# Two-layer hybrid model: latent attention, linear scans, Fourier mixing, gated feed-forward

A Trainium2 kernel in raw Bass, and a series of changes to it. Each change is traced through the code, then its result is given.

The kernel keeps all its SBUF data in one tensor `ar`, carved by `alloc` and rewound through `top[0]` between phases, and accumulates matmuls in eight PSUM banks handed out by `Banks`. Weights stream through three `ring` slots: `fetch` makes the sync engine wait for the token in `released` and then starts the load, and `Loader` serves tiles of 128 output columns two to a slot. The tensor engine multiplies, the vector and scalar engines evacuate and normalise, and the GpSimd queue issues the other loads and stores. Each compute instruction, or the last of a group of matmuls or transposes, increments its engine's semaphore, consumers wait on the returned tokens, and `barrier()` makes all five engines wait for the last token of each compute engine and for every DMA started by `dma`.

## The inputs

The reference program's inputs, by name, type and shape:

~~~text
x: float32 [1, 1024, 1024]
c: float32 [1, 1024]
ctx: float32 [1, 256, 1024]
c_ctx: float32 [1024]
w_mod: float32 [1, 1024, 6144]
b_mod: float32 [1, 6144]
norm1_g: float32 [1, 1024]
norm2_g: float32 [1, 1024]
w_in: float32 [1, 1024, 2752]
q_norm_g: float32 [1, 256]
w_uq: float32 [1, 256, 768]
kv_norm_g: float32 [1, 128]
w_ukv: float32 [1, 128, 1024]
lb_param: float32 [1, 2, 512]
hg_norm_g: float32 [1, 256]
w_fourier: float32 [1, 256, 256]
w_out: float32 [1, 1024, 1024]
w_gate_up: float32 [1, 1024, 5632]
w_down: float32 [1, 2816, 1024]
final_norm_g: float32 [1024]
mem_2: float32 [1, 256, 1024]
rel_bias_2: float32 [32, 6]
mix_norm_g_2: float32 [1, 1024]
w_in_2: float32 [1, 1024, 2176]
w_in_vres_2: float32 [0, 1024, 16]
attn_q_norm_2: float32 [1, 64]
attn_k_norm_2: float32 [1, 64]
attn_sinks_2: float32 [1, 6]
rwkv_mu_2: float32 [1, 1280]
rwkv_mu_vres_2: float32 [0, 16]
rwkv_w0_2: float32 [1, 384]
rwkv_w2_2: float32 [1, 32, 384]
rwkv_a0_2: float32 [1, 384]
rwkv_a2_2: float32 [1, 32, 384]
rwkv_v0_2: float32 [0, 384]
rwkv_v2_2: float32 [0, 16, 384]
rwkv_g2_2: float32 [1, 64, 384]
rwkv_k_k_2: float32 [1, 384]
rwkv_k_a_2: float32 [1, 384]
rwkv_r_k_2: float32 [1, 6, 64]
rwkv_ln_w_2: float32 [1, 384]
rwkv_ln_b_2: float32 [1, 384]
mem_norm_g_2: float32 [1, 1024]
w_mem_kv_2: float32 [1, 1024, 512]
mem_q_norm_2: float32 [1, 64]
mem_k_norm_2: float32 [1, 64]
w_out_2: float32 [1, 1024, 1024]
ffn_norm_g_2: float32 [1, 1024]
w_up_2: float32 [1, 1024, 5632]
conv_w_2: float32 [1, 3, 5632]
conv_b_2: float32 [1, 5632]
w_down_2: float32 [1, 2816, 1024]
~~~

## The kernel

This version passes the check below. Parts that the changes do not touch are left out, as marked.

~~~python
import math
from contextlib import ExitStack
import concourse.bass as bass
from concourse import mybir
F32 = mybir.dt.float32
I32 = mybir.dt.int32
ALU = mybir.AluOpType
ACT = mybir.ActivationFunctionType
AX = mybir.AxisListType.X
T = 1024
TC = 256
TT = T + TC
SLOT = 2816
NSLOT = 3
VECS = {}
def vec_layout(names):
    at = 0
    for name, n in names:
        VECS[name] = (at, n)
        at += n
    return at
VEC_NAMES = [
# ... lines 23 to 27 left out
NVEC = vec_layout(VEC_NAMES)
class Engine:
    def __init__(self, eng, sem):
        self.eng, self.sem, self.n, self.seen = eng, sem, 0, {}
    def wait(self, *toks):
        for tok in toks:
            if tok is None:
                continue
            if isinstance(tok, list):
                self.wait(*tok)
                continue
            sem, val = tok
            if self.seen.get(id(sem), 0) < val:
                self.seen[id(sem)] = val
                self.eng.wait_ge(sem, val)
    def __call__(self, ins):
        self.n += 1
        ins.then_inc(self.sem, 1)
        return (self.sem, self.n)
    def last(self):
        return (self.sem, self.n) if self.n else None
class Banks:
    def __init__(self, ps, freed, groups):
        self.ps, self.freed, self.groups, self.i = ps, freed, groups, 0
    def take(self, pe):
        b, n = self.groups[self.i % len(self.groups)]
        self.i += 1
        for k in range(b, b + n):
            pe.wait(self.freed[k])
        return b, self.ps[:, b * 512:(b + n) * 512]
    def free(self, b, n, *toks):
        for k in range(b, b + n):
            self.freed[k] = list(toks)
def build(nc, D):
    ctx = ExitStack()
    with ctx:
        ar = ctx.enter_context(nc.sbuf_tensor("ar", [128, 53100], F32))
        ps = ctx.enter_context(nc.psum_tensor("ps", [128, 4096], F32))
        def sem(name):
            return ctx.enter_context(nc.semaphore(name))
        V = Engine(nc.vector, sem("s_v"))
        A = Engine(nc.scalar, sem("s_a"))
        P = Engine(nc.tensor, sem("s_p"))
        G = Engine(nc.gpsimd, sem("s_g"))
        S = Engine(nc.sync, sem("s_s"))
        freed = [None] * 8
# ... lines 74 to 76 left out
        def alloc(n):
            a = top[0]
            top[0] += n
            assert top[0] <= 53100, top[0]
            return ar[:, a:a + n]
        vec = alloc(NVEC)
        IDN = alloc(128)
        ONE = alloc(128)
        BLK = alloc(128)
        small = alloc(256)
        ring = [alloc(SLOT) for _ in range(NSLOT)]
        ring_sem = [sem(f"s_w{i}") for i in range(NSLOT)]
        released = []
        def v(name, i=0, rows=slice(0, 128)):
            return vec[rows, VECS[name][0] + i:VECS[name][0] + i + 1]
        dma_sems = [[sem(f"s_d{i}"), 0] for i in range(24)]
        dma_at = [0]
        def dma(q, out, in_, *after):
            s = dma_sems[dma_at[0] % len(dma_sems)]
            dma_at[0] += 1
            if s[1]:
                q.wait((s[0], s[1]))
            q.wait(*after)
            q.eng.dma_start(out, in_).then_inc(s[0], 16)
            s[1] += 16
            return (s[0], s[1])
        def fetch(src):
            i = len(released)
            n = src.shape[1]
            if i >= NSLOT:
                assert released[i - NSLOT] is not None
                S.wait(released[i - NSLOT])
            nc.sync.dma_start(ring[i % NSLOT][:, 0:n], src).then_inc(ring_sem[i % NSLOT], 16)
            released.append(None)
            return i, ring[i % NSLOT][:, 0:n], (ring_sem[i % NSLOT], 16 * (i // NSLOT + 1))
        def release(i, tok):
            released[i] = tok
        def barrier():
            toks = [x.last() for x in (V, A, P, G)] + [(s[0], s[1]) for s in dma_sems if s[1]]
            for x in (V, A, P, G, S):
                x.wait(toks)
            return toks
        def mm_group(out, pairs, start=True, stop=True):
            for n, (lhs, rhs) in enumerate(pairs):
                ins = nc.tensor.matmul(out, lhs, rhs, start=start and n == 0, stop=stop and n == len(pairs) - 1)
            return ins
        t_c = [dma(G, vec, D["vecs"]), dma(G, ar[:, NVEC:NVEC + 384], D["cst"])]
        for x in (V, A, P):
            x.wait(t_c)
        def split_blocks(n):
            return [(a, min(512, n - a)) for a in range(0, n, 512)]
        def rstd_all(dst, srcs, cols, scale, eps, sq, ones, after, func=None):
            done = []
            sq_read = [None, None]
            blocks = split_blocks(cols)
            held = [B8.take(P) for _ in blocks]
            for k, src in enumerate(srcs):
                A.wait(after, sq_read[k % 2])
                t_sq = A(nc.scalar.activation(sq[k % 2][:, 0:cols], src, ACT.Square))
                P.wait(t_sq)
                for (a, n), (b, o) in zip(blocks, held):
                    ins = nc.tensor.matmul(o[:, 0:n], ones, sq[k % 2][:, a:a + n],
                                           start=(k == 0), stop=(k == len(srcs) - 1), skip_group_check=True)
                sq_read[k % 2] = P(ins)
            for (a, n), (b, o) in zip(blocks, held):
                A.wait(sq_read[(len(srcs) - 1) % 2])
                t1 = A(nc.scalar.activation(dst[:, a:a + n], o[:, 0:n], ACT.Ln, bias=eps, scale=scale))
                B8.free(b, 1, t1)
                A.wait(t1)
                done.append(A(nc.scalar.activation(dst[:, a:a + n], dst[:, a:a + n], ACT.Exp, scale=-0.5)))
            return done
        def project(w, nk, src, cols, t_in, evac):
            P.wait(t_in)
            last = None
            for a, n in split_blocks(cols):
                b, o = B8.take(P)
                last = P(mm_group(o[:, 0:n], [(w[:, k * 128:(k + 1) * 128], src(k, a, n)) for k in range(nk)]))
                B8.free(b, 1, evac(a, n, o[:, 0:n], last))
            return last
        eps = v("eps")
        mod = alloc(96)
        mix = alloc(8192)
        h_base = top[0]
        ft = h_base + 8192
        hx = ar[:, h_base:ft]
        hxt = [hx[:, k * 1024:(k + 1) * 1024] for k in range(8)]
        def normed(tiles, cols, r, gain, shift, t_r):
            out = []
            for k, x in enumerate(tiles):
                V.wait(t_r)
                t = V(nc.vector.scalar_tensor_tensor(x, x, gain(k), r[:, 0:cols], ALU.mult, ALU.mult))
                if shift is not None:
                    A.wait(t)
                    t = A(nc.scalar.activation(x, x, ACT.Identity, bias=shift(k)))
                out.append(t)
            return out
        class Loader:
            def __init__(self, src, n):
                self.src, self.n, self.i = src, n, 0
            def next(self):
                if self.i % 2 == 0:
                    self.slot, self.w, self.t = fetch(self.src[self.i // 2])
                j = self.i % 2
                self.i += 1
                return self.w[:, j * 1024:(j + 1) * 1024], self.t
            def used(self, tok):
                if self.i % 2 == 0 or self.i == self.n:
                    release(self.slot, tok)
        copies = [0]
        def copy(out, in_, *after):
            copies[0] += 1
            if copies[0] % 2:
                A.wait(*after)
                return A(nc.scalar.activation(out, in_, ACT.Copy))
            V.wait(*after)
            return V(nc.vector.tensor_copy(out, in_))
        def block_tail(w_out, xsrc, gate, save, gain, shift):
            top[0] = h_base
            alloc(8192)
            sq = [alloc(1024), alloc(1024)]
            rb = alloc(1024)
            t_x = [dma(G, hx[:, 2048 * i:2048 * i + 2048].rearrange("p (k t) -> p k t", k=2),
                       xsrc[256 * i:256 * i + 256, :].rearrange("(k p) t -> p k t", p=128)) for i in range(4)]
            WO = Loader(w_out, 8)
            tr = []
            for m in range(8):
                w, t_w = WO.next()
                def evac(a, n, o, t):
                    V.wait(t, t_x[m // 2])
                    x = hxt[m][:, a:a + n]
                    if gate is None:
                        tr.append(V(nc.vector.tensor_tensor(x, o, x, ALU.add)))
                    else:
                        tr.append(V(nc.vector.scalar_tensor_tensor(x, o, gate(m), x, ALU.mult, ALU.add)))
                    return tr[-1]
                WO.used(project(w, 8, lambda k, a, n: mix[:, k * 1024 + a:k * 1024 + a + n], 1024, t_w, evac))
            t_s = dma(G, save.rearrange("(k p) t -> p k t", p=128), hx.rearrange("p (k t) -> p k t", k=8), tr)
            t_r = rstd_all(rb, hxt, 1024, 1.0 / 1024, eps, sq, ONE, tr)
            V.wait(t_s)
            t_h = normed(hxt, 1024, rb, gain, shift, [t_r])
            return t_h, t_s
# ... lines 218 to 225 left out
                def evac(a, n, o, t):
                    V.wait(t, t_x[m // 2])
                    x = hxt[m][:, a:a + n]
                    if gate is None:
                        tr.append(V(nc.vector.tensor_tensor(x, o, x, ALU.add)))
                    else:
                        tr.append(V(nc.vector.scalar_tensor_tensor(x, o, gate(m), x, ALU.mult, ALU.add)))
                    return tr[-1]
# ... lines 234 to 238 left out
        def modulation(m0, m1):
            b, o = B8.take(P)
            for m in range(m0, m1, 2):
                i, w, t_w = fetch(D["w_mod"][m // 2])
                P.wait(t_w, t_cs)
                for j in range(2):
                    c = 2 * (m + j)
                    t = P(mm_group(o[:, c:c + 2],
                                   [(w[:, (j * 8 + k) * 128:(j * 8 + k + 1) * 128], cs[:, 2 * k:2 * k + 2])
                                    for k in range(8)]))
                release(i, t)
            V.wait(t)
            o3 = o[:, 2 * m0:2 * m1].rearrange("p (m c) -> p m c", c=2)
            bm = vec[:, VECS["bmod"][0] + m0:VECS["bmod"][0] + m1].rearrange("p (m c) -> p m c", c=1)
            t = V(nc.vector.tensor_tensor(mod[:, 2 * m0:2 * m1].rearrange("p (m c) -> p m c", c=2), o3,
                                          bm.to_broadcast([128, m1 - m0, 2]), ALU.add))
            B8.free(b, 1, t)
            return t
        def mcol(part, k, c=0):
            i = 2 * (8 * part + k) + c
            return mod[:, i:i + 1]
# ... lines 260 to 272 left out
        hct = [hc[:, k * 256:(k + 1) * 256] for k in range(8)]
        t_x = [dma(G, h[:, 2048 * i:2048 * i + 2048].rearrange("p (k t) -> p k t", k=2),
                   D["xT"][256 * i:256 * i + 256, :].rearrange("(k p) t -> p k t", p=128)) for i in range(4)]
        t_x.append(dma(G, hc.rearrange("p (k t) -> p k t", k=8),
                       D["ctxT"].rearrange("(k p) t -> p k t", p=128)))
        sq = [alloc(1024), alloc(1024)]
        rb = alloc(1024)
        rc = alloc(256)
        t_r = rstd_all(rb, ht, 1024, 1.0 / 1024, eps, sq, ONE, t_x)
        t_h = normed(ht, 1024, rb, lambda k: gx[:, k:k + 1], lambda k: mcol(0, k), [t_r, t_gx])
        t_rc = rstd_all(rc, hct, 256, 1.0 / 1024, eps, sq, ONE, t_x)
        t_h += normed(hct, 256, rc, lambda k: gc[:, k:k + 1], lambda k: mcol(0, k, 1), [t_rc, t_gx])
        P.wait(t_h)
        barrier()
        top[0] = work
        def hsrc(k, a, n):
            return ht[k][:, a:a + n] if a < 1024 else hct[k][:, a - 1024:a - 1024 + n]
        WI = Loader(D["w_in"], 20)
        cq = mix[:, 4096:6144]
        cosb = mix[:, 6144:7168]
        sinb = mix[:, 7168:8192]
        ckv = alloc(1280)
        kpe = alloc(1280)
        rb = alloc(1280)
        vt = alloc(5120)
        sq = [vt[:, 0:1280], vt[:, 1280:2560]]
        t_rope = [dma(G, cosb, D["rope"][0]), dma(G, sinb, D["rope"][1])]
        tq = []
        for m in range(2):
            w, t_w = WI.next()
            WI.used(project(w, 8, hsrc, 1024, t_w,
                            lambda a, n, o, t: tq.append(copy(cq[:, m * 1024 + a:m * 1024 + a + n], o, t)) or tq[-1]))
        w, t_w = WI.next()
        tk = []
        WI.used(project(w, 8, hsrc, TT, t_w, lambda a, n, o, t: tk.append(copy(ckv[:, a:a + n], o, t)) or tk[-1]))
        w, t_w = WI.next()
        tp = []
        def rope_first(dst):
            def evac(a, n, o, t):
                if a >= 1024:
                    tp.append(copy(dst[:, a:a + n], o, t))
                else:
                    V.wait(t, t_rope)
                    tp.append(V(nc.vector.tensor_tensor(dst[:, a:a + n], o, cosb[:, a:a + n], ALU.mult)))
                return tp[-1]
            return evac
        def rope_second(dst, tmp):
            def evac(a, n, o, t):
                V.wait(t, t_rope, tp)
                t1 = V(nc.vector.tensor_tensor(tmp[:, a:a + n], o, sinb[:, a:a + n], ALU.mult))
                V.wait(t1)
                tp.append(V(nc.vector.tensor_tensor(dst[:, a:a + n], dst[:, a:a + n], tmp[:, a:a + n], ALU.add)))
                return t1
            return evac
        WI.used(project(w, 8, hsrc, TT, t_w, rope_first(kpe)))
        w, t_w = WI.next()
        WI.next()
        WI.used(project(w, 8, hsrc, 1024, t_w, rope_second(kpe, rb)))
        t_kpe = list(tp)
        t_r = rstd_all(rb, [cq[:, 0:1024], cq[:, 1024:2048]], 1024, 1.0 / 256, eps, sq, ONE, [tq, tp])
        t_cq = normed([cq[:, 0:1024], cq[:, 1024:2048]], 1024, rb, lambda k: v("gq", k), None, [t_r])
        A.wait(t_cq)
        t_r = rstd_all(rb, [ckv], TT, 1.0 / 128, eps, sq, ONE, [tk, t_cq])
        t_ckv = normed([ckv], TT, rb, lambda k: v("gkv", k), None, [t_r])
        qn = alloc(4096)
        qpe = alloc(2048)
        kn = alloc(5120)
        i, w, t_w = fetch(D["w_uq"])
        P.wait(t_w, t_cq)
# ... lines 342 to 365 left out
        P.wait(t_qk, t_kpe)
        barrier()
        SC = Banks(ps, freed, [(0, 3), (3, 3)])
        OT = Banks(ps, freed, [(6, 1), (7, 1)])
        Pb = [mix[:, 6144:7424], ckv]
        Tb = [rb, cq[:, 0:1280]]
        st = alloc(64)
# ... lines 373 to 398 left out
        def values(u):
            hh, qb = units[u]
            P.wait(sc_done[u])
            A.wait(tb_free[u % 2])
            V.wait(tb_free[u % 2])
            tt = []
            for a, n in split_blocks(TT):
                b, o = OT.take(P)
                for j in range(0, n, 128):
                    ins = nc.tensor.transpose(o[:, j:j + 128], Pb[u % 2][:, a + j:a + j + 128], IDN)
                t = P(ins)
                tt.append(copy(Tb[u % 2][:, a:a + n], o[:, 0:n], t))
                OT.free(b, 1, tt[-1])
            p_free[u % 2] = t
            b, o = OT.take(P)
            P.wait(tt)
            t = P(mm_group(o[:, 0:128], [(vt[:, c * 512 + hh * 128:c * 512 + hh * 128 + 128],
                                          Tb[u % 2][:, c * 128:c * 128 + 128]) for c in range(10)]))
            tb_free[u % 2] = t
            t = copy(mix[:, hh * 1024 + qb * 128:hh * 1024 + qb * 128 + 128], o[:, 0:128], t)
            OT.free(b, 1, t)
            return t
        scores(0)
        for u in range(1, 32):
            scores(u)
            values(u - 1)
        values(31)
        barrier()
        top[0] = work
        masks = alloc(14 * 128).bitcast(I32)
        rst = alloc(TT)
        t_mk = [dma(G, masks, D["hmask"]), dma(G, rst, D["rst128"])]
        it = alloc(10 * 256)
        O = mix[:, 6144:8192]
        i, w, t_w = fetch(D["w_i"])
        P.wait(t_w)
        for c in range(10):
            b, o = B8.take(P)
            t = P(mm_group(o[:, 0:256], [(hsrc(k, c * 128, 128), w[:, k * 256:k * 256 + 256]) for k in range(8)]))
            t_i = copy(it[:, c * 256:c * 256 + 256], o[:, 0:256], t)
            B8.free(b, 1, t_i)
        release(i, t)
        P.wait(V.last(), A.last())
        q = alloc(1024)
        z = alloc(TT)
# ... lines 444 to 447 left out
        X = [alloc(1024), alloc(1024)]
# ... lines 449 to 451 left out
        Qh = [alloc(1024), alloc(1024)]
        St = [mix[:, 4096:4608], mix[:, 4608:5120]]
        tot = small[:, 64:84]
        KV = Banks(ps, freed, [(0, 2)])
        H8 = Banks(ps, freed, [(b, 1) for b in range(2, 8)])
        def blk(x, L):
            return x[:, 0:1024].rearrange("p (n two l) -> p n two l", two=2, l=L)
        for hh in range(4):
            barrier()
            w, t_w = WI.next()
            tz = []
            def silu_q(a, n, o, t):
                A.wait(t)
                tz.append(A(nc.scalar.activation(q[:, a:a + n], o, ACT.Silu)))
                return tz[-1]
            WI.used(project(w, 8, hsrc, 1024, t_w, silu_q))
            t_q = list(tz)
            for d in range(2):
                w, t_w = WI.next()
                V.wait(P.last())
                A.wait(P.last(), V.last())
                V.wait(A.last())
                tz = []
                WI.used(project(w, 8, hsrc, TT, t_w,
                                lambda a, n, o, t: tz.append(copy(z[:, a:a + n], o, t)) or tz[-1]))
                A.wait(tz)
# ... lines 478 to 537 left out
                for lv in range(8):
                    L = 64 >> (lv - 1) if lv else 0
# ... lines 540 to 581 left out
            b, o = H8.take(P)
            P.wait(t_sc, V.last())
            for c in range(8):
                iv = it[:, c * 256 + hh * 64:c * 256 + hh * 64 + 64]
# ... lines 586 to 594 left out
            H8.free(b, 1, t_o)
        barrier()
        o3 = O.rearrange("p (n v) -> p n v", v=64)
        top[0] = work
# ... lines 599 to 613 left out
        def silu_g(m):
            def evac(a, n, o, t):
                A.wait(t)
                tz.append(A(nc.scalar.activation(zg[:, m * 1024 + a:m * 1024 + a + n], o, ACT.Silu)))
                return tz[-1]
            return evac
        for m in range(2):
            w, t_w = WI.next()
            WI.used(project(w, 8, hsrc, 1024, t_w, silu_g(m)))
        P.wait(t_on)
        for m in range(2):
            for half in range(2):
                b, o = B8.take(P)
                for j in range(4):
                    c = half * 4 + j
                    ins = nc.tensor.transpose(o[:, j * 128:j * 128 + 128],
                                              O[:, c * 256 + m * 128:c * 256 + m * 128 + 128], IDN)
                t = P(ins)
                V.wait(t, tz)
                a = m * 1024 + half * 512
                t = V(nc.vector.scalar_tensor_tensor(mix[:, 4096 + a:4096 + a + 512], o, v("ghg", m),
                                                     zg[:, a:a + 512], ALU.mult, ALU.mult))
                B8.free(b, 1, t)
        barrier()
        top[0] = work
        fn = alloc(2048)
        cs_t = [alloc(4096), alloc(4096)]
        Y = alloc(4096)
        Z = alloc(2048)
        fmat = alloc(256)
        wf = alloc(512)
        t_f = [dma(G, fmat, D["fmat"]), dma(G, wf, D["w_f"])]
        i, w, t_w = fetch(D["w_fn"])
        P.wait(t_w)
        t_fn = []
        for c in range(8):
            b, o = B8.take(P)
            t = P(mm_group(o[:, 0:256], [(hsrc(k, c * 128, 128), w[:, k * 256:k * 256 + 256]) for k in range(8)]))
            t_fn.append(copy(fn[:, c * 256:c * 256 + 256], o[:, 0:256], t))
            B8.free(b, 1, t_fn[-1])
        release(i, t)
# ... lines 655 to 657 left out
        for j in range(4):
            tab = cs_t[j % 2]
            t_d = dma(G, tab, D["dft"][j], t_free[j % 2])
            P.wait(t_d)
            for m in range(2):
                b, o = B8.take(P)
                t = P(mm_group(o, [(fn[:, c * 256 + m * 128:c * 256 + m * 128 + 128], tab[:, c * 512:c * 512 + 512])
                                   for c in range(8)]))
                t_y.append(copy(Y[:, (2 * (j // 2) + m) * 1024 + (j % 2) * 512:][:, 0:512], o, t))
# ... lines 667 to 672 left out
                b, o = B8.take(P)
                t = P(mm_group(o, [(fmat[:, 0:128], Y[:, m * 1024 + a:m * 1024 + a + 512]),
                                   (fmat[:, 128:256], Y[:, (2 + m) * 1024 + a:(2 + m) * 1024 + a + 512])]))
                t_z.append(copy(Z[:, m * 1024 + a:m * 1024 + a + 512], o, t))
                B8.free(b, 1, t_z[-1])
        P.wait(t_z)
        t_mix = []
        for m in range(2):
            t = project(wf[:, m * 256:m * 256 + 256], 2, lambda k, a, n: Z[:, k * 1024 + a:k * 1024 + a + n], 1024, None,
                        lambda a, n, o, t: t_mix.append(copy(mix[:, 6144 + m * 1024 + a:6144 + m * 1024 + a + n], o, t))
                        or t_mix[-1])
        barrier()
        modulation(16, 48)
        barrier()
        top[0] = h_base
        V.wait(V.last())
        sc2 = mod[:, 64:80].rearrange("p (m c) -> p c m", c=2)
        t_g2 = V(nc.vector.scalar_tensor_tensor(g2, sc2[:, 0, :], 1.0,
                                                vec[:, VECS["g2"][0]:VECS["g2"][0] + 8], ALU.add, ALU.mult))
        V.wait(t_g2)
        t_h, t_s = block_tail(D["w_out"], D["xT"], lambda m: mcol(2, m), D["x1"],
                                       lambda k: g2[:, k:k + 1], lambda k: mcol(3, k))
        P.wait(t_h)
        top[0] = ft
        barrier()
        rest = alloc(14 * 1024)
        act = [mix[:, k * 1024:(k + 1) * 1024] for k in range(8)] + [rest[:, k * 1024:(k + 1) * 1024] for k in range(14)]
        stage = [alloc(1024), alloc(1024)]
        t_act = []
# ... lines 702 to 708 left out
            def ev_gate(a, n, o, t):
                A.wait(t, s_free[m % 2])
                tg.append(A(nc.scalar.activation(sg[:, a:a + n], o, ACT.Silu)))
                return tg[-1]
            def ev_up(a, n, o, t):
                V.wait(t, tg)
                t_act.append(V(nc.vector.tensor_tensor(dst[:, a:a + n], o, sg[:, a:a + n], ALU.mult)))
                return t_act[-1]
            hs = lambda k, a, n: hxt[k][:, a:a + n]
            project(w[:, 0:1024], 8, hs, 1024, t_w, ev_gate)
            release(i, project(w[:, 1024:2048], 8, hs, 1024, t_w, ev_up))
            s_free[m % 2] = t_act[-1]
        tr = down(act, t_act, D["w_dn"], D["x1"], t_s, lambda m: mcol(5, m))
        barrier()
        top[0] = ft
        sq = [alloc(1024), alloc(1024)]
        rb = alloc(1024)
        t_r = rstd_all(rb, hxt, 1024, 1.0 / 1024, eps, sq, ONE, tr)
        t_h = normed(hxt, 1024, rb, lambda k: v("gfin", k), None, [t_r])
        t_s = dma(G, D["x2"].rearrange("(k p) t -> p k t", p=128), hx.rearrange("p (k t) -> p k t", k=8), t_h)
        t_r = rstd_all(rb, hxt, 1024, 1.0 / 1024, eps, sq, ONE, t_h)
        V.wait(t_s)
        t_h = normed(hxt, 1024, rb, lambda k: v("mixg", k), None, [t_r])
        P.wait(t_h)
        barrier()
        top[0] = ft
        ohr = alloc(384)
        relb = alloc(6)
        bst = alloc(2304)
        t_o = [dma(G, ohr[0:33, :], D["onehot"]), dma(G, relb[0:33, :], D["relb"])]
        P.wait(t_o)
        tb = []
        for hh in range(6):
# ... lines 742 to 745 left out
            B8.free(b, 1, tb[-1])
        t_b = dma(G, D["skew"].rearrange("h (q m) -> q h m", m=384), bst.rearrange("p (h m) -> p h m", h=6), tb)
        barrier()
        top[0] = ft
        bias = alloc(1536)
        sink = alloc(6)
        t_bias = [dma(G, bias.rearrange("p (h j) -> p h j", h=6),
                      D["skew"][:, 127:127 + 128 * 383].rearrange("h (q m) -> q h m", m=383)[:, :, 0:256], t_b),
                  dma(G, sink, D["sink"])]
        W2 = Loader(D["w_in2"], 17)
        memx = alloc(2048)
        mt = [memx[:, k * 256:(k + 1) * 256] for k in range(8)]
        sq = [alloc(1024), alloc(1024)]
        rb = alloc(1024)
        t_x = dma(G, memx.rearrange("p (k t) -> p k t", k=8), D["memT"].rearrange("(k p) t -> p k t", p=128))
        t_r = rstd_all(rb, mt, 256, 1.0 / 1024, eps, sq, ONE, t_x)
        t_mh = normed(mt, 256, rb, lambda k: v("memg", k), None, [t_r])
# ... lines 763 to 780 left out
        release(i, t)
        def head_norm(x, cols, gain, after):
            A.wait(V.last())
            t_r = rstd_all(rb, [x], cols, 1.0 / 64, eps, sq, BLK, after)
            return normed([x], cols, rb, lambda k: gain, None, [t_r])
# ... lines 786 to 810 left out
        SC = Banks(ps, freed, [(0, 3), (3, 3)])
        OT = Banks(ps, freed, [(6, 1), (7, 1)])
# ... lines 813 to 822 left out
        def win_scores(u):
# ... lines 824 to 870 left out
            ready[u] = V(nc.vector.tensor_tensor(pb, pb, rs.rearrange("p (h j) -> p h j", j=1)
                                                 .to_broadcast([128, nh, n]), ALU.mult))
        def shape(u):
            if u < 8:
                return 6, qa, [(0, 128 if u == 0 else 256)], u
            return 4, qm, [(0, 256)], u - 8
        def key(u, hh, r):
            if u < 8:
                a = max(0, (u - 1) * 128)
                return kd[r, (hh // 3) * 1024 + a:(hh // 3) * 1024 + (u + 1) * 128]
            return mk[r, (hh // 2) * 256:(hh // 2) * 256 + 256]
        def win_values(u):
            nh, x, keys, rows = shape(u)
            n = keys[0][1]
            P.wait(ready[u])
            A.wait(tb_free[u % 2])
            V.wait(tb_free[u % 2])
            blocks = [(hh, kb) for hh in range(nh) for kb in range(2) if n == 256 or kb == 1]
            tt = []
            for g0 in range(0, len(blocks), 4):
                b, o = OT.take(P)
                part = blocks[g0:g0 + 4]
                for j, (hh, kb) in enumerate(part):
                    ins = nc.tensor.transpose(o[:, j * 128:j * 128 + 128],
                                              Pb[u % 2][:, hh * 256 + kb * 128:hh * 256 + kb * 128 + 128], IDN)
                t = P(ins)
                w_ = len(part) * 128
                tt.append(copy(Tb[u % 2][:, g0 * 128:g0 * 128 + w_], o[:, 0:w_], t))
                OT.free(b, 1, tt[-1])
            p_free[u % 2] = t
            b, o = OT.take(P)
            P.wait(tt)
            for hh in range(nh):
                mine = [j for j, bb in enumerate(blocks) if bb[0] == hh]
                pr = []
                for j in mine:
                    kb = blocks[j][1]
                    if u < 8:
                        c = u - 1 + kb
                        vv = va[:, c * 128 + (hh // 3) * 64:][:, 0:64]
                    else:
                        vv = mv[:, kb * 256 + hh * 64:][:, 0:64]
                    pr.append((vv, Tb[u % 2][:, j * 128:j * 128 + 128]))
                r = slice(64 * (hh % 2), 64 * (hh % 2) + 64)
                ins = mm_group(o[r, (hh // 2) * 128:(hh // 2) * 128 + 128], pr)
            t = P(ins)
            tb_free[u % 2] = t
            m0 = 0 if u < 8 else 6144
            dst = mix[:, m0:m0 + (nh // 2) * 1024].rearrange("p (h t) -> p h t", t=1024)[:, :, rows * 128:rows * 128 + 128]
            t = copy(dst, o[:, 0:(nh // 2) * 128].rearrange("p (h t) -> p h t", t=128), t)
            OT.free(b, 1, t)
        win_scores(0)
        for u in range(1, 16):
            win_scores(u)
            win_values(u - 1)
        win_values(15)
        barrier()
        top[0] = ft
        raw = [alloc(1024) for _ in range(10)]
        omu = small[:, 40:50]
        oka = small[:, 50:53]
        muc = vec[:, VECS["mu"][0]:VECS["mu"][0] + 10]
        V(nc.vector.tensor_scalar(omu, muc, -1.0, 1.0, ALU.mult, ALU.add))
        t_mu = V(nc.vector.tensor_scalar(oka, vec[:, VECS["ka"][0]:VECS["ka"][0] + 3], -1.0, 1.0, ALU.mult, ALU.add))
        order = [9] + [g3 * 3 + p for p in range(3) for g3 in range(3)]
        t_raw = []
        for n_, m in enumerate(order):
            w, t_w = W2.next()
            b, o = B2.take(P)
            P.wait(t_w)
# ... lines 941 to 950 left out
            t_raw.append(t2)
        barrier()
        after_raw = top[0]
        top[0] = h_base
        lw = alloc(384)
        rmask = alloc(9 * 128)
        rst64 = alloc(1024)
        t_l = [dma(G, lw, D["lora"]), dma(G, rmask, D["rmask"]), dma(G, rst64, D["rst64"])]
        M_SU, M_IU, M_LO = [rmask[:, j * 128:j * 128 + 128] for j in range(3)]
        M_UP = {1 << j: rmask[:, (3 + j) * 128:(4 + j) * 128] for j in range(6)}
# ... lines 961 to 966 left out
        UW = alloc(2048)
        MT = alloc(1024)
        NN = alloc(1024)
        SS = alloc(1024)
        assert top[0] <= ft
        top[0] = after_raw
        sg = alloc(1024)
# ... lines 974 to 984 left out
        def bc4(m, rows=slice(0, 128), n=4, w_=128):
            return m[rows].rearrange("p (c t) -> p c t", c=1).to_broadcast([m[rows].shape[0], n, w_])
        def th(x, w_=128):
            return x.rearrange("p (c t) -> p c t", t=w_)
        for p in range(3):
# ... lines 990 to 1071 left out
            AT, AM, TT_, TN = aa[:, 0:512], aa[:, 512:1024], cc[:, 0:512], cc[:, 512:1024]
            AK, Yp, PP = e1[:, 0:512], e1[:, 512:1024], e2[:, 0:256]
            V.wait(A.last())
            A.wait(V.last())
            t_grp = []
            for j in range(2):
                R = slice(64 * j, 64 * j + 64)
                for qd in range(2):
# ... lines 1080 to 1082 left out
                    def quad(f):
                        b, o = B8.take(P)
                        for n_, b_ in enumerate(bs):
                            ins = f(o[:, n_ * 128:n_ * 128 + 128], n_, b_)
                        return b, o, P(ins)
                    def mat(x, y):
                        return quad(lambda o_, n_, b_: nc.tensor.matmul(o_, x[R, cs_(b_)], y[R, cs_(b_)],
                                                                        start=True, stop=True))
                    def masked(dst, m, bo, *after):
                        b, o, t = bo
                        V.wait(t, *after)
                        t1 = V(nc.vector.tensor_tensor(th(dst), th(o), bc4(m), ALU.mult))
                        B8.free(b, 1, t1)
                        return t1
                    V.wait(P.last())
                    A.wait(P.last())
                    t_at = masked(AT, M_SU, mat(Bh, Ah))
                    t_tn = masked(TN, M_LO, mat(Ah, Bh))
# ... lines 1101 to 1108 left out
                    for Lv in (2, 4, 8, 16, 32):
# ... lines 1110 to 1123 left out
                        for (b, o, t), dst in res:
                            A.wait(P.last())
                            t1 = A(nc.scalar.activation(dst, o, ACT.Copy))
                            B8.free(b, 1, t1)
# ... lines 1128 to 1184 left out
            for c in range(1, 15):
                b, o = B8.take(P)
                P.wait(t_s, t_grp)
                for j in range(2):
                    R = slice(64 * j, 64 * j + 64)
# ... lines 1190 to 1199 left out
            for qd in range(2):
                b, o = B8.take(P)
                for j in range(2):
                    R = slice(64 * j, 64 * j + 64)
# ... lines 1204 to 1223 left out
                V.wait(t)
                t1 = V(nc.vector.scalar_tensor_tensor(ya, o, -1.0 / 64, ya, ALU.mult, ALU.add))
                B8.free(b, 1, t1)
            A.wait(t1)
            t_r = rstd_all(e1, [y], 1024, 1.0 / 64, v("geps"), [cc, cc], BLK, t1)
            V.wait(t_r)
            t1 = V(nc.vector.scalar_tensor_tensor(y, y, v("lnw", p), e1, ALU.mult, ALU.mult))
            V.wait(t1)
            t1 = V(nc.vector.scalar_tensor_tensor(y, y, v("lnb", p), bonus, ALU.add, ALU.add))
            V.wait(t1)
            t_mix = V(nc.vector.tensor_tensor(bonus, y, gg, ALU.mult))
        barrier()
        t_h, t_s = block_tail(D["w_out2"], D["x2"], None, D["x3"], lambda k: v("ffg", k), None)
        P.wait(t_h)
        barrier()
        top[0] = ft
        rest = alloc(14 * 1024)
        act = [mix[:, k * 1024:(k + 1) * 1024] for k in range(8)] + [rest[:, k * 1024:(k + 1) * 1024] for k in range(14)]
        stage = [alloc(1024), alloc(1024)]
        t_act = []
        hs = lambda k, a, n: hxt[k][:, a:a + n]
        s_free = [None, None]
        for m in range(22):
            i, w, t_w = fetch(D["w_up"][m])
            P.wait(t_w)
            dst = act[m]
            x = stage[m % 2]
            for half, acc in ((0, x), (1, dst)):
# ... lines 1252 to 1256 left out
                t = P(ins)
                A.wait(t, s_free[m % 2] if half == 0 else None)
                t1 = A(nc.scalar.activation(acc, o, ACT.Identity, bias=v("cb", mm), scale=v("cw", 88 + mm)))
                V.wait(t1)
# ... lines 1261 to 1274 left out
        for i in range(4):
            dma(G, D["out"][256 * i:256 * i + 256, :].rearrange("(k p) t -> p k t", p=128),
                hx[:, 2048 * i:2048 * i + 2048].rearrange("p (k t) -> p k t", k=2), tr)
        barrier()
def weights(np, w, cols=None):
    if cols is not None:
        w = w[:, cols]
    K, M = w.shape
    return np.ascontiguousarray(w.reshape(K // 128, 128, M // 128, 128).transpose(2, 1, 0, 3)).reshape(M // 128, 128, K)
def pairs(np, t):
    n, p, w = t.shape
    return np.ascontiguousarray(t.reshape(n // 2, 2, p, w).transpose(0, 2, 1, 3)).reshape(n // 2, p, 2 * w)
def wide(np, w):
    K, M = w.shape
    return np.ascontiguousarray(w.reshape(K // 128, 128, M).transpose(1, 0, 2)).reshape(128, K // 128 * M)
def layout(x):
# ... lines 1291 to 1293 left out
    def col(t):
        return np.ascontiguousarray(t.reshape(-1, 128).T)
# ... lines 1296 to 1299 left out
    V = {
# ... lines 1301 to 1314 left out
        "cb": col(a["conv_b_2"][0]),
    }
    m["vecs"] = np.concatenate([V[n] for n, _ in VEC_NAMES], 1)
    i = np.arange(128)
    eye = np.eye(128, dtype=f)
    blk = (i[:, None] // 64 == i[None] // 64).astype(f)
    m["cst"] = np.concatenate([eye, np.ones((128, 128), f), blk], 1)
    m["w_mod"] = pairs(np, weights(np, a["w_mod"][0]))
    w = a["w_in"][0]
    swap = np.arange(64) ^ 16
    kr = 384 + np.arange(64)
    r = np.arange
    cols = [r(384), kr, kr, kr[swap], kr[swap], kr, kr]
    for hh in range(4):
        cols += [448 + hh * 128 + r(128), 960 + hh * 128 + r(128), 1472 + hh * 128 + r(128)]
    cols += [2240 + r(256)]
    wi = weights(np, w, np.concatenate(cols))
    wi = np.concatenate([wi, wi[:1]]) if wi.shape[0] % 2 else wi
    m["w_in"] = pairs(np, wi)
    m["w_i"] = wide(np, w[:, 1984:2240])
    m["w_fn"] = wide(np, w[:, 2496:2752])
    hd = r(4) * 192
    pe = [hd[k] + 128 + r(64) for k in range(4)]
    cols = np.concatenate([hd[k] + r(128) for k in range(4)] + pe + [p[swap] for p in pe])
    m["w_uq"] = weights(np, a["w_uq"][0], cols).transpose(1, 0, 2).reshape(128, 2048)
    cols = np.concatenate([k * 256 + r(128) for k in range(4)] + [k * 256 + 128 + r(128) for k in range(4)])
    m["w_ukv"] = a["w_ukv"][0][:, cols]
    rows = np.repeat(np.arange(16, dtype=f), 64)
    colp = np.tile(np.arange(64, dtype=f), 16)
# ... lines 1344 to 1346 left out
    m["rope"] = np.stack([np.tile(np.cos(ang).T, (2, 1)), np.tile((np.sin(ang) * sgn).T, (2, 1))]).astype(f)
    hm = []
    for d in range(2):
        for lv in range(1, 8):
            Lh = 64 >> (lv - 1)
            k = (i[:, None] // (2 * Lh) == i[None] // (2 * Lh)) & (i[:, None] % (2 * Lh) < Lh) & (i[None] % (2 * Lh) >= Lh)
            hm.append(k if d == 0 else k.T)
    m["hmask"] = np.concatenate(hm, 1).astype(np.int32)
    m["rst128"] = np.tile((r(TT) % 128 != 0).astype(f), (128, 1))
# ... lines 1356 to 1370 left out
    w = a["w_in_2"][0]
    cols = [r(384), 384 + r(64), 384 + r(64), 448 + r(64), 448 + r(64), 1920 + r(256), 640 + 1152 + r(128)]
    for p in range(3):
        cols += [640 + g3 * 384 + p * 128 + r(128) for g3 in range(3)]
    wi = weights(np, w, np.concatenate(cols))
    m["w_in2"] = pairs(np, np.concatenate([wi, wi[:1]]) if wi.shape[0] % 2 else wi)
    m["w_va"] = wide(np, w[:, 512:640])
    wm = a["w_mem_kv_2"][0]
# ... lines 1379 to 1389 left out
    m["lora"] = np.concatenate([a["rwkv_w2_2"][0], a["rwkv_a2_2"][0], a["rwkv_g2_2"][0]], 0)
    same = i[:, None] // 64 == i[None] // 64
    rm = [same & (i[:, None] < i[None]), same & (i[:, None] <= i[None])]
    up = [(i[:, None] // (2 * L) == i[None] // (2 * L)) & (i[:, None] % (2 * L) < L) & (i[None] % (2 * L) >= L)
          for L in (1, 2, 4, 8, 16, 32)]
    m["rmask"] = np.concatenate(rm + [up[0].T] + up, 1).astype(f)
    m["rst64"] = np.tile((r(1024) % 64 != 0).astype(f), (128, 1))
    m["w_out2"] = pairs(np, weights(np, a["w_out_2"][0]))
    gu = weights(np, a["w_up_2"][0])
    m["w_up"] = np.concatenate([gu[:22], gu[22:]], 2)
    m["w_dn2"] = weights(np, a["w_down_2"][0])
    return {k: np.ascontiguousarray(t) for k, t in m.items()}
def kernel(**inputs):
    import numpy as np
    import concourse.bacc as bacc
    from concourse.bass_utils import run_bass_kernel_spmd as run
    nc = bacc.Bacc("TRN2", target_bir_lowering=False, num_devices=1)
    m = layout(inputs)
    D = {}
    for k, t in m.items():
        D[k] = nc.dram_tensor("in_" + k, list(t.shape), mybir.dt.from_np(t.dtype), kind="ExternalInput").ap()
    for k in ("x1", "x2", "x3"):
        D[k] = nc.dram_tensor(k, [1024, 1024], F32, kind="Internal").ap()
    D["skew"] = nc.dram_tensor("skew", [6, 128 * 384], F32, kind="Internal").ap()
    D["out"] = nc.dram_tensor("out", [1024, 1024], F32, kind="ExternalOutput").ap()
    build(nc, D)
    r = run(nc, [{"in_" + k: t for k, t in m.items()}], core_ids=[0])
    return np.ascontiguousarray(r.results[0]["out"].T)[None]
~~~

## The check

Each version is built for the chip and then run in the instruction-level simulator with its race detector on. The run must end, and the outputs must be finite and agree with the reference within bounds. A version can fail by a data race (a PSUM bank conflict among them), a semaphore race, a deadlock, NaN or inf, wrong values, a read of memory that it has not written, or a refusal by the build. The simulator fills memory that was never written with NaN and refuses most reads of bytes that still belong to an earlier tile.

## Change 1, to the kernel above

This one passes the check and is taken as given; some later changes start from it.

~~~diff
--- before.py
+++ after.py
@@ -58,7 +58,7 @@
     def free(self, b, n, *toks):
         for k in range(b, b + n):
             self.freed[k] = list(toks)
-def build(nc, D):
+def build(nc, D, dbg=None, upto=99):
     ctx = ExitStack()
     with ctx:
         ar = ctx.enter_context(nc.sbuf_tensor("ar", [128, 53100], F32))
@@ -103,9 +103,7 @@
         def fetch(src):
             i = len(released)
             n = src.shape[1]
-            if i >= NSLOT:
-                assert released[i - NSLOT] is not None
-                S.wait(released[i - NSLOT])
+            S.wait(released[i - NSLOT] if i >= NSLOT else None)
             nc.sync.dma_start(ring[i % NSLOT][:, 0:n], src).then_inc(ring_sem[i % NSLOT], 16)
             released.append(None)
             return i, ring[i % NSLOT][:, 0:n], (ring_sem[i % NSLOT], 16 * (i // NSLOT + 1))
@@ -116,6 +114,9 @@
             for x in (V, A, P, G, S):
                 x.wait(toks)
             return toks
+        def dump(name, ap, toks):
+            if dbg is not None:
+                dma(G, dbg(name, [ap.shape[0], ap.shape[1]]), ap, toks)
         def mm_group(out, pairs, start=True, stop=True):
             for n, (lhs, rhs) in enumerate(pairs):
                 ins = nc.tensor.matmul(out, lhs, rhs, start=start and n == 0, stop=stop and n == len(pairs) - 1)
~~~

## Change 2, to the kernel above

~~~diff
--- before.py
+++ after.py
@@ -287,7 +287,7 @@
         top[0] = work
         def hsrc(k, a, n):
             return ht[k][:, a:a + n] if a < 1024 else hct[k][:, a - 1024:a - 1024 + n]
-        WI = Loader(D["w_in"], 20)
+        WI = Loader(D["w_in"], 19)
         cq = mix[:, 4096:6144]
         cosb = mix[:, 6144:7168]
         sinb = mix[:, 7168:8192]
~~~

The change lowers the tile count given to the `WI` loader from 20 to 19 and leaves `cols` and the `WI.next()` calls as they are. Two things are to be checked: whether the `ring` slot of the last pair stays unrefilled until its second tile has been read, and whether `released` holds the token of that pair's last reader when a later `fetch` waits on it.

The twenty tiles of `w_in` form ten pairs, and the last pair holds tiles 18 and 19, read by the loop `for m in range(2):` with `silu_g(m)`. The nineteenth `next` sees `self.i` at 18, fetches `self.src[9]` and raises `self.i` to 19. `used` then finds `self.i == self.n` and releases the slot with the token of the `m = 0` projection, one tile early. The twentieth `next` sees 19, which is odd, so it does not call `fetch`; it returns columns 1024 to 2047 of the same slot. No `fetch` stands between these two calls, so none there waits on the early token.

After the twentieth `next`, `self.i` is 20. `used` takes the even branch and `release` assigns `released[i] = tok` again, replacing the early token by that of the `m = 1` projection. `fetch(D["w_fn"])` and all later fetches come after this assignment. The slot is reused by the third of them, which waits for the later token. The value 19 matches `self.i` nowhere else.

Verdict: it passes the check.

Result: the version passed the check.

## Change 3, on top of change 1

This one passes the check and is taken as given; a later change starts from it.

~~~diff
--- before.py
+++ after.py
@@ -103,7 +103,9 @@
         def fetch(src):
             i = len(released)
             n = src.shape[1]
-            S.wait(released[i - NSLOT] if i >= NSLOT else None)
+            if i >= NSLOT:
+                assert released[i - NSLOT] is not None
+                S.wait(released[i - NSLOT])
             nc.sync.dma_start(ring[i % NSLOT][:, 0:n], src).then_inc(ring_sem[i % NSLOT], 16)
             released.append(None)
             return i, ring[i % NSLOT][:, 0:n], (ring_sem[i % NSLOT], 16 * (i // NSLOT + 1))
@@ -117,6 +119,7 @@
         def dump(name, ap, toks):
             if dbg is not None:
                 dma(G, dbg(name, [ap.shape[0], ap.shape[1]]), ap, toks)
+                barrier()
         def mm_group(out, pairs, start=True, stop=True):
             for n, (lhs, rhs) in enumerate(pairs):
                 ins = nc.tensor.matmul(out, lhs, rhs, start=start and n == 0, stop=stop and n == len(pairs) - 1)
@@ -425,7 +428,11 @@
             values(u - 1)
         values(31)
         barrier()
+        dump("attn", mix[:, 0:4096], [V.last(), A.last()])
         top[0] = work
+        if upto < 2:
+            barrier()
+            return
         masks = alloc(14 * 128).bitcast(I32)
         rst = alloc(TT)
         t_mk = [dma(G, masks, D["hmask"]), dma(G, rst, D["rst128"])]
@@ -636,6 +643,7 @@
                                                      zg[:, a:a + 512], ALU.mult, ALU.mult))
                 B8.free(b, 1, t)
         barrier()
+        dump("hg", mix[:, 4096:6144], [V.last()])
         top[0] = work
         fn = alloc(2048)
         cs_t = [alloc(4096), alloc(4096)]
@@ -683,6 +691,10 @@
                         lambda a, n, o, t: t_mix.append(copy(mix[:, 6144 + m * 1024 + a:6144 + m * 1024 + a + n], o, t))
                         or t_mix[-1])
         barrier()
+        dump("fn", mix[:, 6144:8192], [V.last(), A.last()])
+        if upto < 3:
+            barrier()
+            return
         modulation(16, 48)
         barrier()
         top[0] = h_base
@@ -727,6 +739,10 @@
         t_r = rstd_all(rb, hxt, 1024, 1.0 / 1024, eps, sq, ONE, tr)
         t_h = normed(hxt, 1024, rb, lambda k: v("gfin", k), None, [t_r])
         t_s = dma(G, D["x2"].rearrange("(k p) t -> p k t", p=128), hx.rearrange("p (k t) -> p k t", k=8), t_h)
+        dump("x2", hx, t_h)
+        if upto < 4:
+            barrier()
+            return
         t_r = rstd_all(rb, hxt, 1024, 1.0 / 1024, eps, sq, ONE, t_h)
         V.wait(t_s)
         t_h = normed(hxt, 1024, rb, lambda k: v("mixg", k), None, [t_r])
@@ -926,6 +942,8 @@
             win_values(u - 1)
         win_values(15)
         barrier()
+        dump("swa", mix[:, 0:3072], [V.last(), A.last()])
+        dump("mem", mix[:, 6144:8192], [V.last(), A.last()])
         top[0] = ft
         raw = [alloc(1024) for _ in range(10)]
         omu = small[:, 40:50]
@@ -1234,6 +1252,10 @@
             V.wait(t1)
             t_mix = V(nc.vector.tensor_tensor(bonus, y, gg, ALU.mult))
         barrier()
+        dump("rw", mix[:, 3072:6144], [V.last()])
+        if upto < 5:
+            barrier()
+            return
         t_h, t_s = block_tail(D["w_out2"], D["x2"], None, D["x3"], lambda k: v("ffg", k), None)
         P.wait(t_h)
         barrier()
@@ -1400,7 +1422,7 @@
     m["w_up"] = np.concatenate([gu[:22], gu[22:]], 2)
     m["w_dn2"] = weights(np, a["w_down_2"][0])
     return {k: np.ascontiguousarray(t) for k, t in m.items()}
-def kernel(**inputs):
+def kernel(_upto=99, _dbg=None, **inputs):
     import numpy as np
     import concourse.bacc as bacc
     from concourse.bass_utils import run_bass_kernel_spmd as run
@@ -1413,6 +1435,11 @@
         D[k] = nc.dram_tensor(k, [1024, 1024], F32, kind="Internal").ap()
     D["skew"] = nc.dram_tensor("skew", [6, 128 * 384], F32, kind="Internal").ap()
     D["out"] = nc.dram_tensor("out", [1024, 1024], F32, kind="ExternalOutput").ap()
-    build(nc, D)
+    dbg = None
+    if _dbg is not None:
+        def dbg(name, shape):
+            _dbg.append("dbg_" + name)
+            return nc.dram_tensor("dbg_" + name, shape, F32, kind="ExternalOutput").ap()
+    build(nc, D, dbg, _upto)
     r = run(nc, [{"in_" + k: t for k, t in m.items()}], core_ids=[0])
     return np.ascontiguousarray(r.results[0]["out"].T)[None]
~~~

## Change 4, on top of change 1

~~~diff
--- before.py
+++ after.py
@@ -117,6 +117,7 @@
         def dump(name, ap, toks):
             if dbg is not None:
                 dma(G, dbg(name, [ap.shape[0], ap.shape[1]]), ap, toks)
+                barrier()
         def mm_group(out, pairs, start=True, stop=True):
             for n, (lhs, rhs) in enumerate(pairs):
                 ins = nc.tensor.matmul(out, lhs, rhs, start=start and n == 0, stop=stop and n == len(pairs) - 1)
@@ -327,7 +328,6 @@
             return evac
         WI.used(project(w, 8, hsrc, TT, t_w, rope_first(kpe)))
         w, t_w = WI.next()
-        WI.next()
         WI.used(project(w, 8, hsrc, 1024, t_w, rope_second(kpe, rb)))
         t_kpe = list(tp)
         t_r = rstd_all(rb, [cq[:, 0:1024], cq[:, 1024:2048]], 1024, 1.0 / 256, eps, sq, ONE, [tq, tp])
@@ -425,7 +425,11 @@
             values(u - 1)
         values(31)
         barrier()
+        dump("attn", mix[:, 0:4096], [V.last(), A.last()])
         top[0] = work
+        if upto < 2:
+            barrier()
+            return
         masks = alloc(14 * 128).bitcast(I32)
         rst = alloc(TT)
         t_mk = [dma(G, masks, D["hmask"]), dma(G, rst, D["rst128"])]
@@ -683,6 +687,10 @@
                         lambda a, n, o, t: t_mix.append(copy(mix[:, 6144 + m * 1024 + a:6144 + m * 1024 + a + n], o, t))
                         or t_mix[-1])
         barrier()
+        dump("fn", mix[:, 6144:8192], [V.last(), A.last()])
+        if upto < 3:
+            barrier()
+            return
         modulation(16, 48)
         barrier()
         top[0] = h_base
@@ -727,6 +735,10 @@
         t_r = rstd_all(rb, hxt, 1024, 1.0 / 1024, eps, sq, ONE, tr)
         t_h = normed(hxt, 1024, rb, lambda k: v("gfin", k), None, [t_r])
         t_s = dma(G, D["x2"].rearrange("(k p) t -> p k t", p=128), hx.rearrange("p (k t) -> p k t", k=8), t_h)
+        dump("x2", hx, t_h)
+        if upto < 4:
+            barrier()
+            return
         t_r = rstd_all(rb, hxt, 1024, 1.0 / 1024, eps, sq, ONE, t_h)
         V.wait(t_s)
         t_h = normed(hxt, 1024, rb, lambda k: v("mixg", k), None, [t_r])
@@ -926,6 +938,8 @@
             win_values(u - 1)
         win_values(15)
         barrier()
+        dump("swa", mix[:, 0:3072], [V.last(), A.last()])
+        dump("mem", mix[:, 6144:8192], [V.last(), A.last()])
         top[0] = ft
         raw = [alloc(1024) for _ in range(10)]
         omu = small[:, 40:50]
~~~

The change adds a `barrier()` to `dump`, several dump calls and early returns on `upto`, and deletes the bare `WI.next()` before `rope_second`'s projection, with `cols` unchanged. Two things are to be checked: whether each later `WI.next()` returns the tile its consumer expects from `cols`, and whether `released` holds a token for the `ring` slot that the `fetch` of `w_i` refills.

In `cols` tiles 0 to 2 are `r(384)`, tile 3 is `kr, kr`, tile 4 is `kr[swap], kr[swap]`, tile 5 is `kr, kr` again, head `hh` has tiles 6 + 3·hh to 8 + 3·hh (columns from 448, 960 and 1472), and tiles 18 and 19 are `2240 + r(256)`. `next` hands out tiles in the order of `self.i`. Five calls now precede head 0, so its `silu_q` call is assigned tile 5, the spare `kr` columns. The call for `d = 0` sees `self.i` at 6, fetches `D["w_in"][3]` and projects `z` with tile 6, the columns meant for `q`. Each later call is one tile behind: the `silu_g` calls get tiles 17 and 18.

After the fifth call `used` sees `self.i` at 5, neither even nor 20, so the third pair's entry in `released` stays None until head 0's `q` is projected, and `wait` skips None. This second fault concerns the slot of tiles 4 and 5; the shift misassigns tiles 6 to 18 without it.

With `upto` at 99 no return is taken, and the wrong projections reach the output through `mix`.

Verdict: it gives wrong values.

Result: the version gave wrong values.

~~~text
output 0 (1, 1024, 1024): relative error 1.392e+00 (under 2e-2 is asked for); farthest at (0, 404, 878): -23.99737548828125 for 21.38067626953125
~~~

## Change 5, on top of change 3

~~~diff
--- before.py
+++ after.py
@@ -1347,7 +1347,7 @@
     swap = np.arange(64) ^ 16
     kr = 384 + np.arange(64)
     r = np.arange
-    cols = [r(384), kr, kr, kr[swap], kr[swap], kr, kr]
+    cols = [r(384), kr, kr, kr[swap], kr[swap]]
     for hh in range(4):
         cols += [448 + hh * 128 + r(128), 960 + hh * 128 + r(128), 1472 + hh * 128 + r(128)]
     cols += [2240 + r(256)]
~~~

The change drops the last two `kr` entries from `cols` in `layout`, leaving the bare `WI.next()` and the count of 20 in `build` as they are. Two things are to be checked: whether each `WI.next()` still returns the tile that its consumer expects, and whether the padded `w_in` holds as many pairs as `WI` fetches.

`r(384)` fills tiles 0 to 2, `kr, kr` tile 3 and `kr[swap], kr[swap]` tile 4. With two `kr` entries gone, head `hh` now starts at tile 5 + 3·hh, with its columns from 448, 960 and 1472 in order, and `2240 + r(256)` gives tiles 17 and 18. `build` still makes five calls of `WI.next()` up to `rope_second`'s weights and then the bare one, which takes tile 5, head 0's `q` columns, and drops it. Head 0's `silu_q` call therefore gets tile 6, the columns from 960; `d = 0` gets tile 7, the columns from 1472; `d = 1` gets tile 8, head 1's columns from 448. The shift lasts to the end: head 3's `d = 1` gets tile 17, a gate tile.

The 19 tiles are odd in number, so `layout` appends `wi[:1]` and `pairs` forms ten pairs. Twenty calls fetch `self.src[0]` to `self.src[9]`, all present and each released at an even `self.i`. No load or wait fails; the second `silu_g` call simply multiplies by tile 19, a copy of tile 0. The heads and gates are finite but computed from the wrong weights.

Verdict: it gives wrong values.

Result: the version gave wrong values.

~~~text
output 0 (1, 1024, 1024): relative error 1.393e+00 (under 2e-2 is asked for); farthest at (0, 384, 447): 27.193862915039062 for -21.576000213623047
~~~
